# A change to a kernel

A Trainium2 kernel in raw Bass. Each change is traced through the code before it is run; then its result is given, and at the end why.

## The inputs

From the reference program:

~~~python
D_MODEL = 1024
BATCH = 1
SEQ = 256
DEPTH = 1
DEC_BATCH = 8
DEC_SEQ = 4
PAST_LEN = 256
PAGE_SIZE = 128
N_HEADS = 8
HEAD_DIM = D_MODEL // N_HEADS
N_KV_HEADS = 2
GROUP = N_HEADS // N_KV_HEADS
N_IDX_HEADS = 8
IDX_DIM = 64
TOPK_MAX = 256
Q_BLOCK = 128
D_CONV = D_MODEL
CONV_WIDTH = 31
N_SUBKEYS = 128
N_EXPERTS = N_SUBKEYS * N_SUBKEYS
PEER_HEADS = 8
PEER_KEY_DIM = 256
PEER_HALF = PEER_KEY_DIM // 2
PEER_TOPK = 16
PEER_CHUNK = 256
N_ADA = 6
EPS = 1e-6
NEG_INF = -1e30
SPLITS = (N_HEADS * HEAD_DIM, N_KV_HEADS * HEAD_DIM, N_KV_HEADS * HEAD_DIM,
          N_IDX_HEADS * IDX_DIM, IDX_DIM, N_IDX_HEADS, 2 * D_CONV, 2 * D_MODEL)
D_IN = sum(SPLITS)
F32 = jnp.float32
kernel_name = 'dsa_conformer_peer_adaln_decode_step'
~~~

The reference program's inputs, by name, type and shape:

~~~text
x_prompt: float32 [1, 256, 1024]
x_sample: float32 [8, 4, 1024]
cache_k: float32 [20, 128, 2, 128]
cache_v: float32 [20, 128, 2, 128]
cache_idx_k: float32 [20, 128, 64]
state_conv: float32 [8, 30, 1024]
page_table: int32 [8, 2]
c_prompt: float32 [1, 1024]
c_sample: float32 [8, 1024]
w_ada: float32 [1024, 6144]
b_ada: float32 [6144]
g_norm1: float32 [1024]
g_norm2: float32 [1024]
w_in: float32 [1024, 6216]
g_q: float32 [128]
g_k: float32 [128]
w_o_attn: float32 [1024, 1024]
w_dw: float32 [31, 1024]
b_dw: float32 [1024]
ln_g: float32 [1024]
ln_b: float32 [1024]
w_conv_out: float32 [1024, 1024]
w_out: float32 [1024, 1024]
w_q_peer: float32 [1024, 2048]
sub_keys1: float32 [128, 128]
sub_keys2: float32 [128, 128]
u_emb: float32 [16384, 1024]
v_emb: float32 [16384, 1024]
~~~

## The kernel

This version passes the check below. Parts that the changes do not touch are left out, as marked.

~~~python
from contextlib import ExitStack
import numpy as np
import concourse.bass as bass
from concourse import mybir
P = 128
D = 1024
KC = D // P
TP, NSEQ, TD = 256, 8, 4
TS = NSEQ * TD
T = TP + TS
NQ = TP // P
NT = NQ + 1
NG = 1 + NSEQ
H, KV = 8, 2
HG = H // KV
IH, ID = 8, 64
CW = 31
LEFT = CW - 1
PAGE, NPAGES = 128, 2
PAST = PAGE * NPAGES
PROMPT_TOPK = TP // 4
SAMPLE_TOPK = (PAST + TD) // 4
NSUB, PH, PTOP = 128, 8, 16
# ... lines 24 to 26 left out
R = 4
# ... lines 28 to 30 left out
CG = ADA_COLS // P
# ... lines 32 to 43 left out
for key in LINEAR:
# ... lines 45 to 48 left out
CW_ADA = 32
def spread(keys, start, each, every=1):
    out, n = [], start
    for i, key in enumerate(keys):
# ... lines 53 to 74 left out
POS = {("ada", g, s): i * R + s for i, g in enumerate(FIRST) for s in range(R)}
LOADS = [g * R + s for g in FIRST for s in range(R)]
for key in PLAN:
    if key[0] not in ("v", "turn"):
# ... lines 79 to 83 left out
MIXED = TP // 4
BEFORE = 32
# ... lines 86 to 101 left out
for key in BANKED:
    if key[0] in ("ki", "qi", "v", "gate_a", "gate_b", "turn", "peer_q"):
        n_evac += 1
        ACT_EVAC[key] = n_evac
    if key[0] in ("k", "q"):
# ... lines 107 to 109 left out
CUT = [key for key in PLAN if any(key[0] in kinds for kinds in STAGES) and key not in (("conv_a", 0), ("conv_g", 0))]
# ... lines 111 to 120 left out
def build(nc, a):
# ... lines 122 to 124 left out
    with ExitStack() as ctx:
        def sb(name, *shape, dt=f32):
            return ctx.enter_context(nc.sbuf_tensor(name, [P] + list(shape), dt))
        def sem(name):
            return ctx.enter_context(nc.semaphore(name))
# ... lines 130 to 137 left out
        with ExitStack() as before_gates:
            def sb_early(name, *shape, dt=f32):
                return before_gates.enter_context(nc.sbuf_tensor(name, [P] + list(shape), dt))
# ... lines 141 to 205 left out
        rz.at = z_at
# ... lines 207 to 222 left out
        r1.at = m_at
        s_prT = r1.take(NPAGES + 1, NSEQ * H * TD)
# ... lines 225 to 239 left out
        windows = xn[:, :, :].rearrange("p k t -> p (k t)")[:, 0:KC * NSEQ * (CW + 1)]\
            .rearrange("p (k b j) -> p k b j", b=NSEQ, j=CW + 1)
        ri = Region(big, i_at + NSEQ * NPAGES * PAGE)
        ri.at = i_at
# ... lines 244 to 248 left out
        assert late.at == KC * T
# ... lines 250 to 264 left out
        assert late.at <= NSUB * TP
        tail = Region(big, NBIG)
        tail.at = NSUB * TP
# ... lines 268 to 272 left out
        NHOT = 4
        parts = sb("parts", 4, TP)
        act = sb("act", 2, T)
        gate2 = sb("gate2", KC, NG)
        hot1 = sb("hot1", NHOT, 2, P, dt=f32r)
        hot2 = sb("hot2", NHOT, P, dt=f32r)
        act_bs = [parts[:, :, :], act_odd]
        pick_at = sb("pick_at", 3, TS, dt=u32)
# ... lines 281 to 292 stand in the diff
        x_dram = nc.dram_tensor("x_dram", [P, KC, T], f32, kind="Internal").ap()
        ps = [ctx.enter_context(nc.psum_tensor(f"ps{b}", [P, 512], f32)) for b in range(8)]
        lin, adab, stb, pa = ps[0:NBANK], ps[2], ps[3], ps[4:8]
        iota_ps = ps[7][:, 0:P]
# ... lines 297 to 311 left out
        u_done = sem("u_done")
        bank_done = sem("bank_done")
        o_done = sem("o_done")
        hi_ready = sem("hi_ready")
        lo_ready = sem("lo_ready")
# ... lines 317 to 319 left out
        s_picked = sem("s_picked")
        s_weighted = sem("s_weighted")
        row_in = [sem(f"row_in{s}") for s in range(NROW)]
        row_zero = sem("row_zero")
# ... lines 324 to 329 stand in the diff
        rhs_hi = sem("rhs_hi")
        rhs_lo = sem("rhs_lo")
        s_attn_hi = sem("s_attn_hi")
        s_attn_lo = sem("s_attn_lo")
# ... lines 334 to 339 left out
        w_hi = sem("w_hi")
# ... lines 341 to 431 left out
        gelued = sem("gelued")
        weighted = sem("weighted")
        y_out = sem("y_out")
        stored = sem("stored")
# ... lines 436 to 440 left out
        def _(sp):
            def load(n, slot):
                sp.dma_start(ring[:, slot, :], a["stream"][n]).then_inc(tile_loaded[slot], 16)
            def load_page(n):
                page = sp.value_load(pages[0:1, n:n + 1], min_val=0, max_val=a["cache_k"].shape[0] - 1)
                for dst, src in ((cache_i[0:ID, n], "cache_i"), (cache_i[ID:P, n], "cache_i"),
                                 (cache_k[:, n].rearrange("p v n -> p (v n)"), "cache_k"), (cache_v[:, n], "cache_v")):
                    sp.dma_start(dst, a[src][bass.ds(page, 1)].rearrange("o p n -> (o p) n")).then_inc(cache_in, 16)
            for n, at in enumerate(LOADS):
                if n < NWIDE:
                    sp.dma_start(wide_tiles[:, n], a["stream"][at]).then_inc(wide_loaded[n], 16)
                    continue
                if n >= NWIDE + R:
                    sp.wait_ge(tile_done, n - R + 1)
                load(at, n % R)
                page, odd = divmod(n - PAGE_POS, 2)
                if 0 <= page < NSEQ * NPAGES and not odd:
                    sp.wait_ge(pages_in, 16)
                    load_page(page)
                late = n - POS["attn_out", 2]
                if 0 <= late < 2 * R:
                    sp.wait_ge(s_mixed, 1)
                    sp.dma_start(late_tiles[:, late], a["stream"][LATE[late]]).then_inc(late_loaded[late], 16)
                if n == POS["conv_out", 0]:
                    sp.wait_ge(qk_ready, len(QK))
                    sp.wait_ge(act_evac, ACT_EVAC["v", NT - 1])
                    sp.dma_start(a["kT"], kT).then_inc(stored, 16)
                    sp.dma_start(a["v_prompt"], vtok[:, 0:NQ, 0:KV * P]).then_inc(stored, 16)
                    sp.dma_start(a["v_sample"], vtok[0:TS, NQ, 0:KV * P]).then_inc(stored, 16)
                    sp.dma_start(a["kiT"], ki[0:ID]).then_inc(stored, 16)
            for c in range(R):
                sp.wait_ge(tile_done, NRING + c - R + 1)
                load(NLIN + c, slot_of(c))
            def load_expert(c, n):
                sp.wait_ge(hi_ready, c + 1)
                sp.wait_ge(lo_ready, c + 1)
                sp.dma_start(ring[:, slot_of(n), :],
                             a["stream"][bass.ds(c + (NLIN + R), 1)].rearrange("o p n -> (o p) n"))\
                    .then_inc(tile_loaded[slot_of(n)], 16)
            def u_turn(g):
                for n in range(R):
                    load_expert(g * R + n, n)
                    sp.wait_ge(gelued, g * R + (n + 1))
                    sp.dma_start(act_dram[:, bass.ds(g * R + n, 1), :].rearrange("p o t -> p (o t)"), act[:, n % 2, 0:TP])\
                        .then_inc(act_stored[n % 2], 16)
                    sp.dma_start(s_act_rows[bass.ds(g * R + n, 1)].rearrange("o p t -> (o p) t"), act[:, n % 2, TP:T])\
                        .then_inc(act_stored[n % 2], 16)
            with sp.Fori(0, NSUB // R - 2) as g:
                u_turn(g)
            sp.wait_ge(gate_copied, 2 * MIXED)
            for s in range(2):
                sp.wait_ge(act_stored[s], 32 * (NSUB // 2 - R))
            for b in range(2):
                sp.dma_start(act_bs[b], act_dram[:, b * R:(b + 1) * R, :]).then_inc(act_loaded[b], 16)
            with sp.Fori(NSUB // R - 2, NSUB // R) as g:
                u_turn(g)
            for s in range(2):
                sp.wait_ge(act_stored[s], 32 * NSUB // 2)
            def v_turn(g, b):
                sp.wait_ge(w_lo, g * R)
                sp.dma_start(act_bs[b], act_dram[:, bass.ds(g * R + R, R), :]).then_inc(act_loaded[b], 16)
# ... lines 502 to 505 left out
            with sp.Fori(0, 5) as g2:
                v_turn(g2 * 2 + 1, 0)
                v_turn(g2 * 2 + 2, 1)
            sp.dma_start(xe, x_dram).then_inc(x_loaded, 16)
# ... lines 510 to 521 stand in the diff
            nc.gpsimd.memset(cs, 0.0).then_inc(zeroed, 1)
            nc.gpsimd.memset(ones[:, :], 1.0).then_inc(zeroed, 1)
            nc.gpsimd.memset(eps, EPS).then_inc(zeroed, 1)
            nc.gpsimd.memset(zp[:, :, 0:LEFT], 0.0).then_inc(zeroed, 1)
# ... lines 526 to 541 left out
            def low_tiles(kinds):
                for n, key in enumerate(CUT):
# ... lines 544 to 573 left out
            pool.wait_ge(lin_lo, CUT.index(("attn_out", 0)))
# ... lines 575 to 577 left out
            pool.wait_ge(stored, 16 * 4)
            for n in range(2):
                pool.dma_start(sk[:, n], a["sub_keys"][n]).then_inc(peer_in, 16)
            low_tiles(("peer_q",))
# ... lines 582 to 588 left out
            for n in range(R):
                cut_low(n, n, *((u_done, n - 1) if n >= 2 else (tile_done, NRING)) if n else (tile_done, NRING - 1))
            with pool.Fori(1, NSUB // R) as g:
                for n in range(R):
                    cut_low(g * R + n, n, u_done, g * R + (n - 1))
# ... lines 594 to 602 left out
            pool.wait_ge(gate_copied, 2 * MIXED)
# ... lines 604 to 609 left out
            for j in range(TS):
                if j == 2:
                    pool.wait_ge(weighted, 18 + D // TP)
                if j >= NROW:
                    pool.wait_ge(row_summed, j - NROW + 1)
# ... lines 615 to 620 stand in the diff
                eng.wait_ge(*ready)
                nc.scalar.activation(xn[:, :, :], src[:, :, :], ACT.Square).then_inc(squares, 1)
            def root(value):
                eng.wait_ge(stats, value)
                nc.scalar.activation(rstd, stb[:, 0:T], ACT.Sqrt, bias=eps, scale=1.0 / D).then_inc(stat_r, 1)
# ... lines 626 to 631 left out
            nc.scalar.activation(cs[:, :, 0:NG], cT, ACT.Sigmoid).then_inc(c_sig, 1)
# ... lines 633 to 635 left out
            for i in range(NFIRST):
                eng.wait_ge(tile_done, (i + 1) * R)
                nc.scalar.activation(m_row[:, i], lin[i % 2][:, 0:P], ACT.Copy).then_inc(ada_copied, 1)
# ... lines 639 to 642 left out
            def group_copy(g):
# ... lines 644 to 646 left out
                nc.scalar.activation(m_row2[:, g % 2], adab[:, 0:P], ACT.Copy).then_inc(ada_copied, 1)
            def turned_copy(g):
                key = ("turn", g)
                eng.wait_ge(group_turned, g - NFIRST + 1)
                nc.scalar.activation(mod[:, g // 2, g % 2 * CG:(g % 2 + 1) * CG],
                                     lin[BANK[key]][:, 0:P].rearrange("p (c g) -> p c g", g=CW_ADA)[:, :, 0:NG],
                                     ACT.Copy).then_inc(act_evac, 1)
            def evac(key, dst, func=ACT.Copy):
                eng.wait_ge(tile_done, POS[key] + 1)
                nc.scalar.activation(dst, lin[BANK[key]][:, 0:T], func).then_inc(act_evac, 1)
            def cut_tile(key):
                n, at = CUT.index(key), POS[key]
                eng.wait_ge(tile_loaded[at % R], loaded(at))
# ... lines 660 to 662 left out
                nc.scalar.activation(split[:, n % 2, 0], ring[:, at % R, :], ACT.Copy).then_inc(lin_hi, 1)
            def cut_rhs(parts, src, k, ready, value, n=T):
                eng.wait_ge(ready, value)
                nc.scalar.activation(parts[:, 0, k * T:k * T + n], src[:, k, 0:n], ACT.Copy).then_inc(rhs_hi, 1)
# ... lines 667 to 669 left out
            for key in HEAD:
                kind, m = key[:2]
                if kind not in ("v", "turn", "ada"):
                    at = POS[key] + 1
                    while at in ADA_AT:
                        at += 1
                    if at in KEY_AT:
                        cut_tile(KEY_AT[at])
# ... lines 678 to 684 left out
                elif kind == "conv_g":
                    eng.wait_ge(tile_done, POS[key] + 1)
                    nc.scalar.activation(sig[:, m], lin[BANK[key]][:, 0:T], ACT.Sigmoid).then_inc(sig_ready, 1)
                    if m == 3:
                        eng.wait_ge(conv_in, 32)
                        nc.scalar.activation(zs[:, :, :, 0:LEFT], staged_s, ACT.Copy).then_inc(state_in, 1)
# ... lines 691 to 699 left out
                else:
# ... lines 701 to 703 left out
                    if key == ("q", 3):
                        eng.wait_ge(z_ready, 2 * KC)
                        nc.scalar.activation(staged_s, zs[:, :, :, TD:TD + LEFT], ACT.Copy).then_inc(conv_staged, 1)
                        nc.scalar.activation(staged_p, zp[:, :, TP:TP + LEFT], ACT.Copy).then_inc(conv_staged, 1)
# ... lines 708 to 736 left out
            for par in range(2):
                cols = slice(par * 128, par * 128 + 128)
                nc.scalar.activation(s_relu[:, :, cols], pa[par][:, 0:256].rearrange("p (m b) -> p m b", m=NPAGES),
                                     ACT.Relu, scale=IDX_SCALE).then_inc(s_relued, 1)
# ... lines 741 to 743 left out
            for n in range(KC):
                cut_tile(CUT[NHEAD + KC + n + 1])
                if n == 0:
                    for k in range(KC):
                        eng.wait_ge(y_normed, k + 1)
                        nc.scalar.activation(y[:, k], y[:, k], ACT.Silu, bias=cvec[:, 2, k:k + 1],
                                             scale=cvec[:, 1, k:k + 1]).then_inc(conv_ready, 1)
# ... lines 751 to 755 left out
            for n in range(NQ * H + 2):
# ... lines 757 to 769 left out
                if 1 <= n <= NQ * H:
# ... lines 771 to 775 left out
                    nc.scalar.activation(prT[:, m % 2, 0:keys], pa[2][:, 0:keys], ACT.Copy).then_inc(turned_copied, 1)
# ... lines 777 to 783 left out
                if n == 13:
                    eng.wait_ge(s_mixed_copied, 4)
                    nc.scalar.activation(hi_all[:, :, TP:T], attn[:, :, TP:T], ACT.Copy).then_inc(s_attn_hi, 1)
# ... lines 787 to 808 left out
            cut_tile(("peer_q", 0))
            eng.wait_ge(tile_done, POS["out", KC - 1] + 1)
            eng.wait_ge(h2_ready, 1)
            nc.scalar.activation(hi_all[:, :, TP:T], h2[:, :, TP:T], ACT.Copy).then_inc(s_rhs_hi, 1)
# ... lines 813 to 816 left out
            def cut_high(c, n, loaded, first=False):
                eng.wait_ge(tile_loaded[slot_of(n)], loaded)
                if not first:
                    eng.wait_ge(hi_used, c - 1)
                    eng.wait_ge(lo_ready, c - 1)
                nc.scalar.activation(split[:, n % 2, 0], ring[:, slot_of(n), :], ACT.Copy).then_inc(hi_ready, 1)
            def first_of(n):
                return 16 * (loads_before(n) + 1)
            eng.wait_ge(stored, 16 * 4)
            for n in range(2 * PH):
                if n + 1 < 2 * PH:
                    cut_tile(("peer_q", n + 1))
# ... lines 829 to 832 left out
                evac(("peer_q", n), qh[:, n])
                if n == 0:
                    for i in range(2):
                        eng.wait_ge(late_done, i + 1)
                        nc.scalar.activation(m_row2[:, i], pa[1 + i][:, 0:P], ACT.Copy).then_inc(late_copied, 1)
                if n == 2:
                    eng.wait_ge(late_turned, 1)
                    nc.scalar.activation(mod[:, 5], pa[3][:, 0:2 * P].rearrange("p (c g) -> p c g", g=CW_ADA)[:, :, 0:NG],
                                         ACT.Copy).then_inc(late_mod, 1)
                if n % 4 == 3:
                    for t in range(NQ):
                        m = n // 4 * NQ + t
                        eng.wait_ge(pscore, m + 1)
                        nc.scalar.activation(sc[:, t, n - 3:n + 1], pa[m % 4][:, :].rearrange("p (a b) -> p a b", b=NSUB),
                                             ACT.Copy).then_inc(pscore_copied, 1)
                    if n % 8 == 7:
                        pair = n // 8
                        eng.wait_ge(s_pscore, pair + 1)
                        nc.scalar.activation(sc[:, NQ, 2 * pair:2 * pair + 2],
                                             (adab, stb)[pair][:, 0:2 * NSUB].rearrange("p (a b) -> p a b", b=NSUB), ACT.Copy)\
                            .then_inc(s_pscore_copied, 1)
            def gelu(c, n, first=False):
                eng.wait_ge(u_done, c + 1)
                if not first:
                    eng.wait_ge(act_stored[n % 2], 32 * (c // 2))
                nc.scalar.activation(act[:, n % 2], ps[n % 2][:, 0:T], ACT.Gelu_apprx_tanh).then_inc(gelued, 1)
            eng.wait_ge(tile_done, NRING)
# ... lines 860 to 874 stand in the diff
                            both = ps[2 + 2 * (n % 2) + pair][:, :].rearrange("p (t a i) -> p a i t", t=2, a=2)
                            nc.scalar.activation(gate_mat[:, :, bass.ds(g * (4 * R) + (4 * (n - BEFORE) + 2 * pair), 2)],
                                                 both[:, 0], ACT.Copy).then_inc(gate_high, 1)
            def exponentials():
# ... lines 879 to 881 left out
            with eng.Fori(1, SOFTMAX // R) as g:
                turn(g, False)
            turn(SOFTMAX // R, False, exponentials)
            with eng.Fori(SOFTMAX // R + 1, TURN // R) as g:
                turn(g, False)
            for n in range(3):
                eng.wait_ge(picks_turned, n + 1)
                nc.scalar.activation(parts[:, n].bitcast(f32r) if n == 2 else parts[:, n], pa[n][:, 0:TP], ACT.Copy)\
                    .then_inc(picks_copied, 1)
# ... lines 891 to 904 stand in the diff
            eng.wait_ge(u_done, NSUB)
            v_turn(0, 0, first=True)
            v_turn(1, 1)
            with eng.Fori(1, NSUB // (2 * R) - 1) as g2:
                v_turn(g2 * 2, 0)
# ... lines 910 to 915 stand in the diff
            steps = [0]
            def step(ins):
                steps[0] += 1
# ... lines 919 to 925 left out
            def over_chunks(v):
                return v.unsqueeze(1).to_broadcast([P, KC, T])
            def wide(v):
                return v.unsqueeze(2).to_broadcast([P, NSEQ, TD])
            dve.wait_ge(c_sig, 1)
            V.tensor_tensor(cs[:, :, 0:NG], cs[:, :, 0:NG], cT, ALU.mult).then_inc(c_silu, 1)
# ... lines 932 to 941 left out
            for half in range(2):
                ks = slice(half * CG, (half + 1) * CG)
                dve.wait_ge(mod_turned, half + 1)
                scale, shift = (pa[half][:, i * P:(i + 1) * P].rearrange("p (c g) -> p c g", g=CW_ADA)[:, :, 0:NG]
                                for i in range(2))
                for which, turned_cols in ((1, scale), (0, shift)):
                    bias = badaT[:, which * KC + half * CG:which * KC + (half + 1) * CG]
                    step(V.tensor_tensor(mod[:, which, ks], turned_cols, bias.unsqueeze(2).to_broadcast([P, CG, NG]),
                                         ALU.add))
                settle(1)
                step(V.tensor_scalar(scl[:, 0, ks], mod[:, 1, ks], 1.0, None, ALU.add))
                settle()
                step(V.tensor_tensor(scl[:, 0, ks], scl[:, 0, ks],
                                     gnorm[:, 0, ks].unsqueeze(2).to_broadcast([P, CG, NG]), ALU.mult))
                settle()
                for k in range(half * CG, (half + 1) * CG):
                    smp = seq(hT[:, k, TP:T])
                    V.tensor_tensor(smp, seq(xn[:, k, TP:T]), wide(scl[:, 0, k, 1:NG]), ALU.mult).then_inc(h_ready, 1)
# ... lines 960 to 962 left out
                    V.tensor_tensor(smp, smp, wide(mod[:, 0, k, 1:NG]), ALU.add).then_inc(h_ready, 1)
# ... lines 964 to 1018 left out
            for par in range(2):
                V.tensor_tensor(wi_diag[0:TS, par * 4:par * 4 + 4], wi[:, par].unsqueeze(2).to_broadcast([TS, 4, TS]),
                                ident[0:TS, 0:TS].unsqueeze(1).to_broadcast([TS, 4, TS]), ALU.mult).then_inc(s_wi, 1)
# ... lines 1022 to 1106 left out
            V.tensor_copy(s_of[0:TS].rearrange("p (b h t) -> p b h t", h=H, t=TD),
                          seq(ident[0:TS, 0:TS]).unsqueeze(2).to_broadcast([TS, NSEQ, H, TD])).then_inc(s_q_ready, 1)
# ... lines 1109 to 1127 left out
            for n in range(NQ * H):
# ... lines 1129 to 1176 left out
                if n == 12:
                    dve.wait_ge(s_out_turned, 1)
                    for g in range(2):
                        for kv in range(KV):
# ... lines 1181 to 1183 left out
                            at = TP + g * TS // 2
# ... lines 1185 to 1200 left out
            dve.wait_ge(act_evac, ACT_EVAC["turn", NGRP - 3])
# ... lines 1202 to 1345 left out
            V.tensor_tensor(parts[:, 3], pa[2][:, 0:TP], parts[:, 2], ALU.subtract).then_inc(gate_cut, 1)
# ... lines 1347 to 1354 left out
            def gate_sum(g, pair, odd):
                both = ps[2 + 2 * odd + pair][:, :].rearrange("p (t a i) -> p a i t", t=2, a=2)
# ... lines 1357 to 1359 left out
            def token_pairs(g, odd, first=False):
                for pair in range(2):
                    if not first:
# ... lines 1363 to 1366 left out
                    if not first:
# ... lines 1368 to 1370 left out
            with dve.Fori(1, MIXED // 2) as g:
                for odd in range(2):
                    token_pairs(g * 2 + odd, odd)
            for pair in range(2):
                dve.wait_ge(hot_used, 2 * (MIXED - 1) + pair + 1)
                gate_sum(MIXED - 1, pair, 1)
            dve.wait_ge(gate_copied, 2 * MIXED)
            def weights(g2, b, n):
                dve.wait_ge(act_loaded[b], g2 * 16 + 16)
                V.tensor_tensor(act_bs[b][:, n], act_bs[b][:, n],
                                gate_mat[:, bass.ds(g2 * (2 * R) + (b * R + n), 1)].rearrange("p o t -> p (o t)"),
                                ALU.mult).then_inc(weighted, 1)
            def low(c, b, n):
                dve.wait_ge(w_hi, c + 1)
                V.tensor_tensor(wr[:, n % 2, 1], act_bs[b][:, n], wr[:, n % 2, 0].bitcast(f32), ALU.subtract)\
                    .then_inc(w_lo, 1)
            def value_low(c, n, used, value):
                dve.wait_ge(hi_ready, c + (NSUB + 1))
                dve.wait_ge(used, value)
                V.tensor_tensor(split[:, n % 2, 1], ring[:, slot_of(n), :], split[:, n % 2, 0].bitcast(f32),
                                ALU.subtract).then_inc(lo_ready, 1)
            def scale_pick(j, turn, slot):
                col = bass.ds(j, 1)
                dve.wait_ge(row_in[slot], turn * 32 + 32)
# ... lines 1395 to 1402 left out
            def v_turns(g2, first=False, last=False, sparse=None, adds=ADDS):
                for i in range(2 * R):
                    b, n = divmod(i, R)
                    c = g2 * (2 * R) + i
                    if first and i == 0:
                        weights(g2, 0, 0)
                    low(c, b, n)
                    slot = adds.index(i) if sparse is not None and i in adds else None
                    if slot is not None:
                        scale_pick(sparse * NROW + slot, sparse, slot)
                    if i + 1 < 2 * R:
# ... lines 1414 to 1420 stand in the diff
            v_turns(0, first=True)
            with dve.Fori(1, SPARSE) as g2:
                v_turns(g2)
            dve.wait_ge(row_zero, 1)
            v_turns(SPARSE, sparse=0)
            with dve.Fori(SPARSE + 1, SPARSE + TURNS) as g2:
                v_turns(g2, sparse=g2 - SPARSE)
            v_turns(SPARSE + TURNS, sparse=TURNS, adds=ADDS[:TS % NROW])
            with dve.Fori(SPARSE + TURNS + 1, NSUB // (2 * R) - 1) as g2:
                v_turns(g2)
            v_turns(NSUB // (2 * R) - 1, last=True)
            dve.wait_ge(x_loaded, 16)
            def first_half(k):
                dve.wait_ge(bank_done, k + 1)
                V.scalar_tensor_tensor(ye[:, k, 0:TP], ps[k][:, 0:TP], gate2[:, k, 0:1], xe[:, k, 0:TP], ALU.mult, ALU.add)\
                    .then_inc(y_half, 1)
            def second_half(k):
                dve.wait_ge(y_half, k + 1)
                V.scalar_tensor_tensor(ye[:, k, 0:TP], ps[k][:, TP:2 * TP], gate2[:, k, 0:1], ye[:, k, 0:TP], ALU.mult,
                                       ALU.add).then_inc(y_out, 1)
# ... lines 1441 to 1457 stand in the diff
            def sums(src, *last_src):
                every = (src, *last_src)
                for n, part in enumerate(every):
                    last = MM(stb[:, 0:T], ones[:, :], part, start=(n == 0), stop=(n == len(every) - 1))
                last.then_inc(stats, 1)
            def bank_of(key):
                if key[0] != "conv_a":
                    free(BANKED.index(key))
# ... lines 1466 to 1478 left out
            def free(n):
# ... lines 1480 to 1488 left out
                elif kind == "out":
                    pe.wait_ge(x1_ready, 3 * m + 3)
                else:
# ... lines 1492 to 1498 stand in the diff
                rhs_h, rhs_l = (g_hi, g_lo) if stage % 2 else (h_hi, h_lo)
                hi, lo = (split[:, n % 2, part].rearrange("p (k m) -> p k m", m=P) for part in range(2))
                out = (bank_of(key) if halves in ((), (0,)) else lin[BANK[key]])[:, 0:T]
                for half in halves or range(2):
                    if half == 0:
                        pe.wait_ge(lin_hi, n + 1)
                        if key == ("peer_q", 0):
                            pe.wait_ge(s_rhs_hi, 1)
                        if key == ("attn_out", 0):
                            pe.wait_ge(s_attn_hi, 1)
                        for k in range(KC):
# ... lines 1510 to 1517 stand in the diff
                        pe.wait_ge(s_attn_lo, 1)
                    for k in range(half * KC // 2, (half + 1) * KC // 2):
                        if first:
                            pe.wait_ge(rhs_lo, stage * KC + k + 1)
                        last = MM(out, hi[:, k], rhs_l[:, k], start=False, stop=False)
                last.then_inc(lin_hi_used, 1) if 1 in (halves or range(2)) else None
                if halves == (0,):
                    return
                pe.wait_ge(lin_lo, n + 1)
                for k in range(KC):
                    last = MM(out, lo[:, k], rhs_h[:, k], start=False, stop=(k == KC - 1))
                last.then_inc(tile_done, 1)
# ... lines 1530 to 1544 left out
            def late_ada(i, s, j):
                if j == 0:
                    pe.wait_ge(late_loaded[i * R + s], 32)
                w = late_tiles[:, i * R + s].rearrange("p (j c m) -> p j c m", j=2, m=P)
                k = 2 * s + j
                for c in range(CG):
                    last = MM(pa[1 + i][c * CW_ADA:(c + 1) * CW_ADA, 0:P], cs[:, k], w[:, j, c], start=(k == 0),
                              stop=(k == KC - 1))
                if k == KC - 1:
                    last.then_inc(late_done, 1)
# ... lines 1555 to 1559 left out
            def turn_group(g):
                key = ("turn", g)
                free(BANKED.index(key))
# ... lines 1563 to 1566 left out
            for i, g in enumerate(FIRST):
# ... lines 1568 to 1574 left out
                if i % 2 == 1:
                    half = i // 2
# ... lines 1577 to 1611 left out
            for n in range(NQ * IH):
# ... lines 1613 to 1629 left out
                if n % 2 == 0:
                    for j in range(2):
                        t, h = divmod(n + j, IH)
                        half = slice(ID * j, ID * j + ID)
# ... lines 1634 to 1645 left out
            pe.wait_ge(cache_in, 16 * 4 * NSEQ * NPAGES)
            for m in range(NPAGES):
                for b in range(NSEQ):
                    for par in range(2):
                        half = slice(ID * par, ID * par + ID)
# ... lines 1651 to 1654 left out
            for par in range(2):
                half = slice(ID * par, ID * par + ID)
# ... lines 1657 to 1673 left out
            for n in range(NQ * H + 2):
# ... lines 1675 to 1680 left out
                if n >= 2:
                    m, half = divmod(n - 2, 2)
# ... lines 1683 to 1705 left out
                if n in (0, 3):
# ... lines 1707 to 1719 left out
                    for kv in range(KV):
                        for m in range(NPAGES + 1):
                            for i in range(4):
                                b = 4 * g + i
                                keys = cache_k[:, b * NPAGES + m, kv] if m < NPAGES else kT[:, kv, TP:T]
                                at = slice(m * P, (m + 1) * P) if m < NPAGES else slice(PAST, PAST + TS)
                                last = MM(stb[i * TS:(i + 1) * TS, at], s_q[:, kv, b], keys, start=False,
# ... lines 1727 to 1762 left out
            for n in range(KC):
                linear_cut(("attn_out", n))
            for n in range(KC):
                linear_cut(("out", n))
            def keep_busy(n):
                for _ in range(n):
                    MM(pa[3][:, 0:T], g_lo[:, 0, 0:P], g_lo[:, 0], start=True, stop=True)
            keep_busy(6)
# ... lines 1771 to 1783 stand in the diff
                        last = nc.tensor.transpose(pa[3][:, i * P:(i + 1) * P], m_row2[:, i], ident[:, :])
                    last.then_inc(late_turned, 1)
                if n % 4 == 3:
                    pe.wait_ge(act_evac, ACT_EVAC["peer_q", n])
# ... lines 1788 to 1804 left out
            def scores(c, n, first=False, gates=None):
                pe.wait_ge(hi_ready, c + 1)
                if not first:
                    pe.wait_ge(gelued, c - 1)
                u_hi, u_lo = (split[:, n % 2, part].rearrange("p (k m) -> p k m", m=P) for part in range(2))
                out = ps[n % 2][:, 0:T]
# ... lines 1811 to 1819 left out
                last.then_inc(u_done, 1)
# ... lines 1821 to 1824 left out
            with pe.Fori(1, TURN // R) as g:
# ... lines 1826 to 1835 left out
            def gate_tokens(q, n, pair, first=False):
                if not first:
                    pe.wait_ge(gate_copied, q * 2 + (pair - 3))
                pe.wait_ge(hot_ready, q * 2 + (pair + 1))
                for j in range(2):
                    s = 2 * pair + j
                    last = MM(ps[2 + 2 * (n % 2) + pair][:, j * 2 * P:(j + 1) * 2 * P], hot2[:, s],
                              hot1[:, s].rearrange("p a i -> p (a i)"), start=True, stop=True)
                last.then_inc(hot_used, 1)
            for n in range(R):
                scores(BEFORE + n, n, gates=lambda pair: gate_tokens(n, n, pair, n < 2))
            with pe.Fori(1, MIXED // R) as g:
                for n in range(R):
                    scores(g * R + (BEFORE + n), n, gates=lambda pair: gate_tokens(g * R + n, n, pair))
            with pe.Fori((BEFORE + MIXED) // R, NSUB // R) as g:
                for n in range(R):
                    scores(g * R + n, n)
            def outputs(c, n, first=False, last=False):
                v = [split[:, n % 2, part].rearrange("p (k m) -> p k m", m=P) for part in range(2)]
                w_both = wr[:, n % 2].rearrange("p a t -> p (a t)")
                def high(k):
                    return MM(ps[k][:, 0:2 * TP], v[0][:, k], w_both, start=first, stop=last)
                def lower(k):
                    return MM(ps[k][:, 0:TP], v[1][:, k], wr[:, n % 2, 0], start=False, stop=False)
                pe.wait_ge(hi_ready, c + (NSUB + 1))
                pe.wait_ge(w_lo, c + 1)
                if last:
                    pe.wait_ge(lo_ready, c + (NSUB + 1))
                    for k in range(KC):
                        lower(k)
                        high(k).then_inc(bank_done, 1)
# ... lines 1867 to 1873 stand in the diff
                for k in range(KC):
                    ins = lower(k)
                ins.then_inc(o_done, 1)
            def samples():
                pe.wait_ge(row_summed, TS)
                pe.wait_ge(y_out, 1)
# ... lines 1880 to 1886 stand in the diff
            with pe.Fori(1, NSUB // R - 1) as g:
                for n in range(R):
                    outputs(g * R + n, n)
            for n in range(R):
                outputs(NSUB - R + n, n, last=n == R - 1)
def constants():
# ... lines 1893 to 1896 left out
    t4 = np.arange(TD)
    key = np.arange(NPAGES)[None, :] * P + p[:, None]
    past = -slope[:, None] * (PAST + t4 - key[:, :, None, None])
    past = np.broadcast_to(past[:, :, None], (P, NPAGES, NSEQ, H, TD))
    ts = np.arange(TS)
    new = -slope[:, None] * (t4 - (ts % TD)[:, None, None])
    new = np.broadcast_to(new[:, None], (TS, NSEQ, H, TD))
    own = np.zeros((TS, PAST + TS))
    same = (ts[:, None] // TD == ts // TD) & (ts <= ts[:, None])
# ... lines 1906 to 1912 left out
def layouts(v):
# ... lines 1914 to 1921 left out
    tiles = {"conv_a": cut(w_conv[:, :D]), "conv_g": cut(w_conv[:, D:]), "ki": cut(np.concatenate([w_ki, w_ki], 1)),
             "qi": cut(w_qi), "k": cut(w_k), "q": cut(w_q), "gate_a": cut(w_gate[:, :D]), "gate_b": cut(w_gate[:, D:]),
             "conv_out": cut(v["w_conv_out"]), "attn_out": cut(v["w_o_attn"]), "out": cut(v["w_out"]),
             "peer_q": cut(v["w_q_peer"])}
# ... lines 1926 to 1928 left out
    for key, n in TILE.items():
# ... lines 1930 to 1975 left out
~~~

## The check

Each version is built for the chip and then run in the instruction-level simulator with its race detector on. The run must end, and the outputs must be finite and agree with the reference within bounds. A version can fail by a data race, a semaphore race, a deadlock, NaN or inf, wrong values, a read of memory that it has not written, or a refusal by the build. The simulator fills memory that was never written with NaN and refuses most reads of bytes that still belong to an earlier tile.

## Change 1, to the kernel above

~~~diff
--- before.py
+++ after.py
@@ -281,12 +281,14 @@
         pick_gate = pick_at[:, 2].bitcast(f32)
         pick_act = sb("pick_act", TS)
         fold = sb("fold", TS)
-        wr = rhs_parts[:, :, :].rearrange("p a n -> p (a n)")[:, 0:4 * TP].rearrange("p (s a t) -> p s a t", a=2, t=TP)
+        wr = hot1[:, :, :, :].rearrange("p n a i -> p (n a i)").rearrange("p (s a t) -> p s a t", a=2, t=TP)
         end = Region(big, NBIG)
         xe = end.take(KC, T)
         ye = end.take(KC, T)
         assert end.at <= 18 * TP
         dtmp = s_sum[:, 0:KC * TS]
+        SHARED = (1, 3, 5)
+        y_low = parts[:, 0:len(SHARED)]
         act_dram = nc.dram_tensor("act_dram", [P, NSUB, TP], f32, kind="Internal").ap()
         s_act_dram = nc.dram_tensor("s_act_dram", [NSUB * P * TS, 1], f32, kind="Internal").ap()
         s_act_rows = s_act_dram.rearrange("(c p t) o -> c p (t o)", p=P, t=TS)
@@ -324,6 +326,9 @@
         row_summed = sem("row_summed")
         s_folded = sem("s_folded")
         y_half = sem("y_half")
+        y_scaled = sem("y_scaled")
+        y_odd = sem("y_odd")
+        s_unfolded = sem("s_unfolded")
         s_scaled = sem("s_scaled")
         x_stored = sem("x_stored")
         x_loaded = sem("x_loaded")
@@ -510,12 +515,14 @@
             with sp.Fori(5, NSUB // (2 * R) - 1) as g2:
                 v_turn(g2 * 2 + 1, 0)
                 v_turn(g2 * 2 + 2, 1)
-            sp.wait_ge(s_scaled, 2)
-            for half in range(2):
-                ks = slice(half * KC // 2, (half + 1) * KC // 2)
-                sp.wait_ge(y_out, ks.stop)
-                sp.dma_start(a["yT"][:, ks], ye[:, ks]).then_inc(stored, 16)
-            sp.wait_ge(stored, 16 * 6)
+            for k in range(0, KC, 2):
+                sp.wait_ge(y_out, sum(n not in SHARED for n in range(k + 2)))
+                sp.wait_ge(y_odd, sum(n < k + 2 for n in SHARED))
+                if k == KC - 2:
+                    sp.wait_ge(s_scaled, 2)
+                    sp.dma_start(a["yT"][:, :, TP:T], ye[:, :, TP:T]).then_inc(stored, 16)
+                sp.dma_start(a["yT"][:, k:k + 2, 0:TP], ye[:, k:k + 2, 0:TP]).then_inc(stored, 16)
+            sp.wait_ge(stored, 16 * 9)
         @block.gpsimd
         def _(pool):
             pool.dma_start(pages[0:1, :], a["pages"]).then_inc(pages_in, 16)
@@ -615,6 +622,19 @@
                 if j >= 2:
                     gather_row(j)
                 gather_score(j)
+            pool.wait_ge(x_loaded, 16)
+            for i, k in enumerate(SHARED):
+                pool.wait_ge(y_scaled, i + 1)
+                pool.wait_ge(y_half, k + 1)
+                nc.gpsimd.tensor_tensor(ye[:, k, 0:TP], ye[:, k, 0:TP], y_low[:, i], ALU.add).then_inc(y_odd, 1)
+                if i == 1:
+                    pool.wait_ge(s_unfolded, 1)
+                    picked = dtmp.rearrange("p (k b t) -> p k b t", b=NSEQ, t=TD)
+                    nc.gpsimd.tensor_tensor(picked, picked, gate2[:, :, 1:NG].unsqueeze(3).to_broadcast([P, KC, NSEQ, TD]),
+                                            ALU.mult).then_inc(s_scaled, 1)
+                    pool.wait_ge(s_scaled, 1)
+                    nc.gpsimd.tensor_tensor(ye[:, :, TP:T], dtmp.rearrange("p (k c) -> p k c", c=TS), xe[:, :, TP:T],
+                                            ALU.add).then_inc(s_scaled, 1)
         @block.scalar
         def _(eng):
             def square_all(src, *ready):
@@ -860,15 +880,15 @@
             for c in range(R):
                 cut_high(c + 1, (c + 1) % R, first_of((c + 1) % R) + 16 * ((c + 1) // R), c == 0)
                 gelu(c, c, c < 2)
-            def turn(g, tokens4, behind_first=None):
+            def turn(g, tokens4, behind=None, at=0):
                 for n in range(R):
                     m = (n + 1) % R
                     cut_high(g * R + (n + 1), m, g * 16 + (first_of(m) + 16 * ((n + 1) // R)))
                     eng.wait_ge(u_done, g * R + (n + 1))
                     eng.wait_ge(act_stored[n % 2], g * 64 + 32 * (n // 2))
                     nc.scalar.activation(act[:, n % 2], ps[n % 2][:, 0:T], ACT.Gelu_apprx_tanh).then_inc(gelued, 1)
-                    if behind_first and n == 0:
-                        behind_first()
+                    if behind and n == at:
+                        behind()
                     if tokens4:
                         for pair in range(2):
                             eng.wait_ge(hot_used, g * (2 * R) + (2 * (n - BEFORE) + pair + 1))
@@ -891,14 +911,18 @@
             turn(TURN // R, False)
             with eng.Fori(BEFORE // R, (BEFORE + MIXED) // R) as g:
                 turn(g, True)
-            with eng.Fori((BEFORE + MIXED) // R, NSUB // R) as g:
+            with eng.Fori((BEFORE + MIXED) // R, NSUB // R - 1) as g:
                 turn(g, False)
+            def high_weights(g, b, n, first=False):
+                eng.wait_ge(weighted, g * R + (n + 1))
+                if not first:
+                    eng.wait_ge(o_done, g * R + (n - 1))
+                nc.scalar.activation(wr[:, n % 2, 0], act_bs[b][:, n], ACT.Copy).then_inc(w_hi, 1)
+            turn(NSUB // R - 1, False, lambda: high_weights(0, 0, 0, True), R - 2)
             def v_turn(g, b, first=False, last=False):
                 for n in range(R):
-                    eng.wait_ge(weighted, g * R + (n + 1))
-                    if not first or n >= 2:
-                        eng.wait_ge(o_done, g * R + (n - 1))
-                    nc.scalar.activation(wr[:, n % 2, 0], act_bs[b][:, n], ACT.Copy).then_inc(w_hi, 1)
+                    if not first or n:
+                        high_weights(g, b, n, first and n < 2)
                     m = (n + 1) % R
                     if not (last and n == R - 1):
                         cut_high(g * R + (NSUB + n + 1), m, g * 16 + (first_of(m) + 16 * (NSUB // R + (n + 1) // R)))
@@ -910,6 +934,12 @@
                 v_turn(g2 * 2 + 1, 1)
             v_turn(NSUB // R - 2, 0)
             v_turn(NSUB // R - 1, 1, last=True)
+            for i, k in enumerate(SHARED):
+                eng.wait_ge(bank_done, k + 1)
+                nc.scalar.activation(y_low[:, i], ps[k][:, TP:2 * TP], ACT.Copy, scale=gate2[:, k, 0:1]).then_inc(y_scaled, 1)
+                if i == 1:
+                    eng.wait_ge(s_folded, 1)
+                    nc.scalar.activation(dtmp, ps[0][:, 0:KC * TS], ACT.Copy).then_inc(s_unfolded, 1)
         @block.vector
         def _(dve):
             V = nc.vector
@@ -1414,7 +1444,7 @@
                         weights(g2, (i + 1) // R, (i + 1) % R)
                     elif not last:
                         weights(g2 + 1, 0, 0)
-                    value_low(c, n, *((u_done, NSUB - 1 + i) if first and i < 2 else (o_done, c - 1)))
+                    value_low(c, n, *((u_done, NSUB) if first and i < 2 else (o_done, c - 1)))
                     if slot is not None:
                         add_row(sparse * NROW + slot, slot)
             SPARSE, TURNS = 3, TS // NROW
@@ -1441,17 +1471,11 @@
             first_half(0)
             for k in range(KC):
                 if k + 1 < KC:
+                    if k + 1 in SHARED:
+                        dve.wait_ge(y_scaled, SHARED.index(k + 1) + 1)
                     first_half(k + 1)
-                second_half(k)
-                if k == 4:
-                    dve.wait_ge(s_folded, 1)
-                    V.tensor_tensor(dtmp.rearrange("p (k b t) -> p k b t", b=NSEQ, t=TD),
-                                    ps[0][:, 0:KC * TS].rearrange("p (k b t) -> p k b t", b=NSEQ, t=TD),
-                                    gate2[:, :, 1:NG].unsqueeze(3).to_broadcast([P, KC, NSEQ, TD]), ALU.mult)\
-                        .then_inc(s_scaled, 1)
-                    dve.wait_ge(s_scaled, 1)
-                    V.tensor_tensor(ye[:, :, TP:T], dtmp.rearrange("p (k c) -> p k c", c=TS), xe[:, :, TP:T], ALU.add)\
-                        .then_inc(s_scaled, 1)
+                if k not in SHARED:
+                    second_half(k)
         @block.tensor
         def _(pe):
             MM = nc.tensor.matmul
@@ -1492,7 +1516,7 @@
                     pe.wait_ge(act_evac, ACT_EVAC[key])
             h_hi, h_lo = (rhs_parts[:, part].rearrange("p (k t) -> p k t", t=T) for part in range(2))
             g_hi, g_lo = (rhs_other[:, part].rearrange("p (k t) -> p k t", t=T) for part in range(2))
-            def linear_cut(key, *halves, between=None):
+            def linear_cut(key, *halves):
                 n = CUT.index(key)
                 stage, = (i for i, kinds in enumerate(STAGES) if key[0] in kinds)
                 first = n == 0 or CUT[n - 1][0] not in STAGES[stage]
@@ -1510,8 +1534,6 @@
                             if first:
                                 pe.wait_ge(rhs_hi, stage * KC + k + 1)
                             MM(out, hi[:, k], rhs_h[:, k], start=(k == 0), stop=False)
-                            if between:
-                                between(k)
                     if key == ("peer_q", 0) and half == 0:
                         pe.wait_ge(s_rhs_lo, 1)
                     if key == ("attn_out", 0) and half == 0:
@@ -1771,13 +1793,15 @@
             pe.wait_ge(chunk_sums, 4)
             pe.wait_ge(squares2, KC)
             sums(y[:, 0], y[:, KC - 1])
-            for s in range(R):
-                for j in range(2):
-                    late_ada(0, s, j)
-                    keep_busy(2)
+            for i in range(2):
+                for s in range(R):
+                    for j in range(2):
+                        late_ada(i, s, j)
+                if i == 0:
+                    keep_busy(4)
             pe.wait_ge(peer_in, 32)
             for n in range(2 * PH):
-                linear_cut(("peer_q", n), between=(lambda k: late_ada(1, k // 2, k % 2)) if n == 0 else None)
+                linear_cut(("peer_q", n))
                 if n == 1:
                     pe.wait_ge(late_copied, 2)
                     for i in range(2):
@@ -1867,7 +1891,9 @@
                         if k == 4:
                             samples()
                     return
-                for k in range(KC):
+                for k in (*range(2, KC), 0, 1) if first else range(KC):
+                    if first and k == 0:
+                        pe.wait_ge(gelued, NSUB)
                     ins = high(k)
                 ins.then_inc(hi_used, 1)
                 pe.wait_ge(lo_ready, c + (NSUB + 1))
@@ -1880,7 +1906,6 @@
                 for k in range(KC):
                     ins = MM(ps[0][:, k * TS:(k + 1) * TS], s_sum[:, k * P:(k + 1) * P], fold[:, :], start=True, stop=True)
                 ins.then_inc(s_folded, 1)
-            pe.wait_ge(gelued, NSUB)
             pe.wait_ge(gate_copied, 2 * MIXED)
             for n in range(R):
                 outputs(n, n, first=n == 0)
~~~

### Trace

1. Hunks in order.
- `wr` moves from `rhs_parts` to `hot1`. New names are `SHARED = (1, 3, 5)` and `y_low = parts[:, 0:3]`.
- New semaphores: `y_scaled`, `y_odd`, `s_unfolded`.
- SP: four paired stores of `ye` plus one sample store, with final `stored` 16 * 9.
- Pool: three adds into `ye`, plus the sample scale and add on `dtmp` and `ye[:, :, TP:T]`.
- ACT: `turn` takes `at`; the last turn is peeled and runs `high_weights(0, 0, 0, True)`. At the end ACT scales half banks into `y_low` and copies `ps[0]` to `dtmp`.
- DVE: `value_low` waits `(u_done, NSUB)` for i < 2. `first_half` of a shared k waits `y_scaled`. `second_half` runs only for unshared k, and the sample code is gone.
- PE: `between` is removed, `late_ada(1, ...)` moves ahead of `peer_q`, and the first `outputs` visits banks 2 to 7, then 0 and 1, with the `gelued` wait moved to k == 0.

2. Shape of `wr`. `hot1` is [P, 4, 2, 128] in f32r, which is 1024 elements. `(s a t)` with a=2 and t=256 gives s=2, also 1024. `w_both` is 512 contiguous f32r columns, a legal moving operand, and `low` bitcasts to f32 as before. The shape fits.

3. Can ACT write `wr` while PE still reads one-hots in `hot1`? The first write follows `eng.wait_ge(weighted, g * R + (n + 1))`, that is weighted >= 1. DVE issues that increment after `dve.wait_ge(gate_copied, 2 * MIXED)`, and its last `gate_sum` calls stand behind `hot_used` 2 * 63 + 1 and + 2 = 128. Matmuls complete in program order, so all `hot1` reads are over. The producers of `hot1` precede `hot_ready`, which precedes those matmuls. The `gate_tokens` lines close it. The producers themselves are left out.

4. Does the peeled turn 31 stall? ACT at n=0 cuts 125 and gelus 124; at n=1 it cuts 126 and gelus 125; at n=2 it cuts 127, gelus 126, then waits weighted 1. DVE needs `act_loaded[0]` >= 16. SP issues that load after `sp.Fori(0, NSUB // R - 2)`, at `act_stored` 32 * 60 on each parity, which is chunks 0 to 119. ACT finished those in turn 29. No wait points back at n=2 of turn 31, so the chain goes forward. At n=3 ACT cuts 128 and gelus 127 after `u_done` 128, and `scores(127)` needs only hi_ready 128, lo_ready 128 and gelued 126.

5. Now that w_hi 1 can come early, can DVE's `lo_ready` increment mix with Pool's last ones? Pool's `cut_low` raises `lo_ready` up to 128 for the u chunks; DVE raises 129 in `value_low`. With the old value 127 at i=0, DVE could have preceded Pool's 128th. The new line waits `(u_done, NSUB)`, and the 128th `u_done` follows Pool's last low part. The changed wait closes this question. It also covers `split[:, 0, 1]`, read last by chunk 126.

6. Counts in the first v turn. n=0 is skipped by `if not first or n:`. n=1 runs with `first and n < 2` true, waits weighted 2, and writes `wr` slot 1. n=2 waits `o_done` >= 1 before rewriting slot 0. Middle: g=2, n=0 waits weighted 9 and o_done 7, so chunk 6, the former user of slot 0, is done. Last: g=31, n=3 waits weighted 128 and o_done 126. `w_hi` gets 128 increments, all from ACT, so no chunk is missed or doubled.

7. First `outputs` on PE: `(*range(2, KC), 0, 1) if first else range(KC)` covers all eight banks with start=True over 512 columns. Banks 2 to 5 held gate products, and `pe.wait_ge(gate_copied, 2 * MIXED)` is kept ahead. Bank 6 carried earlier turns whose copies precede the gates, and bank 7 holds `iota_ps`, which DVE reads for the one-hots, all of them ahead of its last `gate_copied`. Banks 0 and 1 are still read by gelu until `gelued` 128, and the wait at k == 0 stands before both writes. Lower parts come after every start, and `hi_used` rides on bank 1, the last one issued. Accumulation is intact.

8. PSUM at the tail: do ACT and DVE meet in a bank? ACT reads `ps[1][:, TP:2 * TP]` after bank_done 2. DVE waits y_scaled 1 before `first_half(1)`, y_scaled 2 before `first_half(3)`, and y_scaled 3 before `first_half(5)`. Each shared bank is read by ACT, then by DVE. The PSUM page of the Trainium skill says reads by two engines in one bank and quadrant collide too, so this wait is needed, and it is present. Bank 0: `samples` waits y_out 1, which is `second_half(0)` alone, since only k = 0, 2, 4, 6, 7 increment `y_out`. ACT reads bank 0 after `s_folded`, when DVE has finished with it.

9. Could the tail lock? ACT at i=1 waits `s_folded` before i=2. PE reaches `samples` after k=4, needing row_summed 32 and y_out 1. DVE gives y_out 1 after y_scaled 1, which needs only bank_done 2. Then `s_folded` lets ACT reach i=2; PE gives bank_done 6; y_scaled 3 frees `first_half(5)`. No cycle arises.

10. Is `parts` free for `y_low`? It is `act_bs[0]`, last holding chunks 120 to 123. Their last readers are ACT `high_weights` and DVE `low`, which ends in w_lo 124. PE waits w_lo 128 before the `bank_done` matmuls that ACT waits for. The last DMA into it is group 30, consumed through `act_loaded`. It is free. `y_low` rows 0 to 2 are each written before Pool's y_scaled wait. A Copy with a `[P, 1]` scale pointer is within what the ScalarE pages allow.

11. Pool work. All operands are SBUF: `ye`, `y_low`, `dtmp`, `gate2`, `xe`. For k=1 it waits y_scaled 1 and y_half 2; for k=3, 2 and 4; for k=5, 3 and 6. DVE's first halves run in order, so `ye[:, k]` is written. `dtmp` aliases `s_sum`; ACT overwrites it after `s_folded`, so PE has read it, and Pool waits `s_unfolded`. The in-place product then has `pool.wait_ge(s_scaled, 1)` before the add reads it, which the GPSIMD page requires across cores in general. `picked` and the broadcast gate are both [P, 8, 8, 4]. `xe` is behind x_loaded 16. Values equal xe + gate * (low + high), as before.

12. Stores. k=0: y_out 1, y_odd 1. k=2: 2, 2. k=4: 3, 3. k=6: 5, 3, with s_scaled 2 for the sample columns. y_out totals 5 and y_odd 3, so all are met. Four earlier stores plus five give 9, matching 16 * 9, and the pieces tile `yT` fully.

13. `late_ada(1, ...)` now writes `pa[2]` before `peer_q`. The last reader seen is ACT's `prT` copy in attention, and the `attn_out` and `out` linears stand between. Its tiles are awaited by `late_loaded`, which SP fills within the `attn_out` and `out` loads, earlier than `peer_q`. `late_done` is still raised for i=0 then i=1, from PE alone. Lines 1727 to 1762 are left out, so another use of `pa[2]` there cannot be seen. The printed `linear_cut` callers no longer pass `between`.

14. Weighing: no printed line yields a fault. The riskiest new access is the early ACT write of `wr` over `hot1`, closed by `weighted` behind `gate_copied` and `hot_used`; next is the ACT and DVE sharing of banks 1, 3 and 5, closed by `y_scaled`. The residue is the unseen lines around `pa[2]` and the `hot1` producers. The version is expected to pass.

Verdict before the run: it passes the check (chance of passing: 86 in 100).

### Result

The version passed the check. It also gave the right result on a Trainium2 chip.

## Why change 1 passed

A near version failed with a semaphore race:

~~~text
SemaphoreRace: DVE (I-5428) increments semaphore 126:lo_ready from 128 to 129 and is not ordered after PE (I-10279)'s wait for it >= 128, which can be met by Pool (I-1477) (incremented it to 128) and also by this update: on hardware the wait may pass after either.
~~~

From that version to this one:

~~~diff
--- before.py
+++ after.py
@@ -1445,5 +1445,5 @@
                     elif not last:
                         weights(g2 + 1, 0, 0)
-                    value_low(c, n, *((u_done, NSUB - 1 + i) if first and i < 2 else (o_done, c - 1)))
+                    value_low(c, n, *((u_done, NSUB) if first and i < 2 else (o_done, c - 1)))
                     if slot is not None:
                         add_row(sparse * NROW + slot, slot)
~~~

The easiest break was `lo_ready`, raised by Pool for the first 128 chunks and then by DVE. In the old order, ACT raised `w_hi` to 1 only after its last gelu, behind `u_done` 128. DVE runs `low(c, b, n)` before `value_low`, so its first `lo_ready` increment inherited that order.

The change runs `high_weights(0, 0, 0, True)` at `R - 2` of the last turn, behind `u_done` 127 only. The other wait of the first `value_low` is `hi_ready` 129, and `cut_high` for it asks, besides its tile's load, only `hi_used` 127 and `lo_ready` 127. Nothing there places DVE after PE's wait for `lo_ready` 128 in the scores of chunk 127, or after Pool's 128th increment.

The near version kept `NSUB - 1 + i`, which is 127 for i = 0. Its message says just this: the DVE increment from 128 to 129 is not ordered after PE's wait >= 128, which Pool's increment also meets. `(u_done, NSUB)` waits for 128, raised by the last matmul of chunk 127, which comes after that wait. The rule is that an increment must be ordered after a wait it could also meet, or after the increments that the wait counted.

The trace in hindsight. The forecast was right. Step 5 decided it: it saw that `w_hi` 1 can now come early and that `u_done` 128 keeps DVE's increments behind Pool's. It put the danger as DVE preceding Pool's 128th increment; the message names the same increment against PE's wait for 128, and the same line orders both. Steps 3, 7 and 13 rested partly on left-out lines: the writers of `hot1`, the earlier use of banks 6 and 7, and `pa[2]` between attention and `late_ada`. The simulator pass settles those for the checker, and the right result on the chip shows no harm there in that run.

To carry over. When work is moved earlier on one engine, list the orders that other engines inherited through its semaphore. Where two engines raise one semaphore in turn, check that the second's first increment still follows every wait which the first's last increment meets, or follows that last increment itself.
